# HGRN2 intra-chunk scores: the diagonal and the small decay levels computed in 32x32 blocks on the tensor engine

A Trainium2 kernel in Tile, reviewed for correctness before it was run.

## The reference

~~~python
import jax, jax.numpy as jnp
from jax import lax
import numpy as np
D_MODEL = 1024
BATCH = 1
SEQ = 1024
DEPTH = 1
HG_HEADS = 4
HG_DK = 128
HG_DV = 128
HG_CHUNK = 64
HG_QK_WIDTH = HG_HEADS * HG_DK
HG_V_WIDTH = HG_HEADS * HG_DV
ATT_Q_HEADS = 8
ATT_KV_HEADS = 2
ATT_GROUP = ATT_Q_HEADS // ATT_KV_HEADS
ATT_HEAD_DIM = 64
ATT_Q_WIDTH = ATT_Q_HEADS * ATT_HEAD_DIM
ATT_KV_WIDTH = ATT_KV_HEADS * ATT_HEAD_DIM
WINDOW = 128
ATT_BLOCK = 128
PROJ_SIZES = (HG_QK_WIDTH, HG_QK_WIDTH, HG_V_WIDTH, HG_V_WIDTH,
              ATT_Q_WIDTH, ATT_KV_WIDTH, ATT_KV_WIDTH, D_MODEL, D_MODEL)
PROJ_WIDTH = sum(PROJ_SIZES)
N_GROUPS = 4
EXPERTS_PER_GROUP = 8
N_EXPERTS = N_GROUPS * EXPERTS_PER_GROUP
TOP_K_IN_GROUP = 2
D_EXPERT = 512
MOE_BLOCK = 256
DN_ALPHA = (2.0 * DEPTH) ** 0.25
DN_BETA = (8.0 * DEPTH) ** -0.25
LN_EPS = 1e-5
RMS_EPS = 1e-6
NEG_INF = -1e30
kernel_name = "hybrid_hgrn2_swa_hiermoe_deepnorm"
def layer_norm(x, g, b):
    xf = x.astype(jnp.float32)
    mu = jnp.mean(xf, axis=-1, keepdims=True)
    var = jnp.mean(jnp.square(xf - mu), axis=-1, keepdims=True)
    return ((xf - mu) * lax.rsqrt(var + LN_EPS) * g.astype(jnp.float32) + b.astype(jnp.float32)).astype(x.dtype)
def hgrn2(q, f_logit, inp, g, lb, norm_w):
    B, S, _ = q.shape
    nc = S // HG_CHUNK
    f32 = jnp.float32
    qf = jax.nn.silu(q.astype(f32))
    f = lb + (1.0 - lb) * jax.nn.sigmoid(f_logit.astype(f32))
    logf = jnp.log(f)
    k = 1.0 - f
    def to_chunks(t, d):
        return t.reshape(B, nc, HG_CHUNK, HG_HEADS, d).transpose(1, 0, 3, 2, 4)
    qc = to_chunks(qf, HG_DK)
    kc = to_chunks(k, HG_DK)
    lc = to_chunks(logf, HG_DK)
    vc = to_chunks(inp.astype(f32), HG_DV)
    tri = jnp.tril(jnp.ones((HG_CHUNK, HG_CHUNK), dtype=bool))
    def step(state, xs):
        qb, kb, vb, lb_c = xs
        b = jnp.cumsum(lb_c, axis=2)
        o_inter = jnp.einsum('bhtk,bhkv->bhtv', qb * jnp.exp(b), state)
        diff = b[:, :, :, None, :] - b[:, :, None, :, :]
        decay = jnp.exp(jnp.where(tri[:, :, None], diff, -jnp.inf))
        scores = jnp.einsum('bhtk,bhtsk,bhsk->bhts', qb, decay, kb)
        o_intra = jnp.einsum('bhts,bhsv->bhtv', scores, vb)
        b_last = b[:, :, -1:, :]
        new_state = (jnp.exp(b_last[:, :, 0, :])[..., None] * state
                     + jnp.einsum('bhsk,bhsv->bhkv', kb * jnp.exp(b_last - b), vb))
        return new_state, o_inter + o_intra
    s0 = jnp.zeros((B, HG_HEADS, HG_DK, HG_DV), f32)
    _, o = lax.scan(step, s0, (qc, kc, vc, lc))
    o = o.transpose(1, 0, 3, 2, 4).reshape(B, S, HG_HEADS, HG_DV)
    o = o * lax.rsqrt(jnp.mean(jnp.square(o), axis=-1, keepdims=True) + RMS_EPS) * norm_w.astype(f32)
    o = o * jax.nn.silu(g.astype(f32).reshape(B, S, HG_HEADS, HG_DV))
    return o.reshape(B, S, HG_V_WIDTH).astype(q.dtype)
def sliding_window_attention(q, k, v, sinks):
    B, S, _ = q.shape
    nb = S // ATT_BLOCK
    f32 = jnp.float32
    qb = q.reshape(B, nb, ATT_BLOCK, ATT_KV_HEADS, ATT_GROUP, ATT_HEAD_DIM)
    pad = ((0, 0), (ATT_BLOCK, 0), (0, 0))
    kp = jnp.pad(k, pad).reshape(B, nb + 1, ATT_BLOCK, ATT_KV_HEADS, ATT_HEAD_DIM)
    vp = jnp.pad(v, pad).reshape(B, nb + 1, ATT_BLOCK, ATT_KV_HEADS, ATT_HEAD_DIM)
    kb = jnp.concatenate([kp[:, :-1], kp[:, 1:]], axis=2)
    vb = jnp.concatenate([vp[:, :-1], vp[:, 1:]], axis=2)
    scale = ATT_HEAD_DIM ** -0.5
    scores = jnp.einsum('bnqhgd,bnkhd->bnhgqk', qb, kb).astype(f32) * scale
    dist = (jnp.arange(ATT_BLOCK)[:, None] + ATT_BLOCK - jnp.arange(2 * ATT_BLOCK)[None, :])
    key_pos = jnp.arange(nb)[:, None] * ATT_BLOCK - ATT_BLOCK + jnp.arange(2 * ATT_BLOCK)[None, :]
    valid = ((dist >= 0) & (dist < WINDOW))[None] & (key_pos >= 0)[:, None, :]
    slopes = jnp.exp2(-8.0 * (jnp.arange(ATT_Q_HEADS, dtype=f32) + 1.0) / ATT_Q_HEADS)
    alibi = slopes.reshape(ATT_KV_HEADS, ATT_GROUP, 1, 1) * dist.astype(f32)
    logits = jnp.where(valid[None, :, None, None], scores - alibi, NEG_INF)
    sink_col = jnp.broadcast_to(sinks.astype(f32).reshape(ATT_KV_HEADS, ATT_GROUP, 1, 1),
                                logits.shape[:-1] + (1,))
    probs = jax.nn.softmax(jnp.concatenate([logits, sink_col], axis=-1), axis=-1)[..., :-1]
    out = jnp.einsum('bnhgqk,bnkhd->bnqhgd', probs.astype(v.dtype), vb)
    return out.reshape(B, S, ATT_Q_WIDTH)
def hierarchical_moe(x, w_rg, b_rg, w_re, b_re, w_gate, w_up, w_down):
    B, S, D = x.shape
    T = B * S
    A = T * TOP_K_IN_GROUP
    P = A + N_EXPERTS * MOE_BLOCK
    NB = P // MOE_BLOCK
    f32 = jnp.float32
    xt = x.reshape(T, D)
    glog = (xt @ w_rg + b_rg).astype(f32)
    gprob = jax.nn.softmax(glog, axis=-1)
    gval, gsel = lax.top_k(glog, 1)
    gw = jnp.take_along_axis(gprob, gsel, axis=-1)
    elog = (xt @ w_re + b_re).astype(f32).reshape(T, N_GROUPS, EXPERTS_PER_GROUP)
    elog_sel = jnp.take_along_axis(elog, gsel[:, :, None], axis=1)[:, 0]
    top_v, top_i = lax.top_k(elog_sel, TOP_K_IN_GROUP)
    weights = gw * jax.nn.softmax(top_v, axis=-1)
    expert_id = (gsel * EXPERTS_PER_GROUP + top_i).astype(jnp.int32)
    flat_e = expert_id.reshape(-1)
    flat_tok = jnp.repeat(jnp.arange(T, dtype=jnp.int32), TOP_K_IN_GROUP)
    flat_w = weights.reshape(-1)
    order = jnp.argsort(flat_e)
    se = flat_e[order]
    counts = jnp.bincount(flat_e, length=N_EXPERTS)
    padded = ((counts + MOE_BLOCK - 1) // MOE_BLOCK) * MOE_BLOCK
    start = jnp.cumsum(counts) - counts
    pend = jnp.cumsum(padded)
    pstart = pend - padded
    dest = pstart[se] + (jnp.arange(A) - start[se])
    slot_tok = jnp.zeros((P,), jnp.int32).at[dest].set(flat_tok[order])
    slot_w = jnp.zeros((P,), f32).at[dest].set(flat_w[order])
    block_expert = jnp.clip(jnp.searchsorted(pend, jnp.arange(NB) * MOE_BLOCK, side='right'),
                            0, N_EXPERTS - 1)
    xbuf = xt[slot_tok].reshape(NB, MOE_BLOCK, D)
    def expert_block(args):
        xb, e = args
        h = jax.nn.silu(xb @ w_gate[e]) * (xb @ w_up[e])
        return h @ w_down[e]
    ybuf = lax.map(expert_block, (xbuf, block_expert)).reshape(P, D)
    y = jnp.zeros((T, D), x.dtype).at[slot_tok].add(ybuf * slot_w[:, None].astype(x.dtype))
    return y.reshape(B, S, D)
def setup_inputs(seed: int = 0) -> dict:
    key = jax.random.key(seed)
    ks = jax.random.split(key, 20)
    n = jax.random.normal
    f32 = jnp.float32
    L = DEPTH
    return {
        "x": n(ks[0], (BATCH, SEQ, D_MODEL), f32),
        "lb_logits": 0.1 * n(ks[1], (DEPTH + 1, HG_QK_WIDTH), f32),
        "w_in": n(ks[2], (L, D_MODEL, PROJ_WIDTH), f32) * D_MODEL ** -0.5,
        "hg_norm_w": 1.0 + 0.02 * n(ks[3], (L, HG_DV), f32),
        "sinks": 0.5 * n(ks[4], (L, ATT_Q_HEADS), f32),
        "w_branch_a": n(ks[5], (L, HG_V_WIDTH, D_MODEL), f32) * HG_V_WIDTH ** -0.5,
        "w_branch_b": n(ks[6], (L, ATT_Q_WIDTH, D_MODEL), f32) * ATT_Q_WIDTH ** -0.5,
        "w_out": n(ks[7], (L, D_MODEL, D_MODEL), f32) * (D_MODEL ** -0.5 * DN_BETA),
        "ln1_g": 1.0 + 0.02 * n(ks[8], (L, D_MODEL), f32),
        "ln1_b": 0.02 * n(ks[9], (L, D_MODEL), f32),
        "router_group_w": n(ks[10], (L, D_MODEL, N_GROUPS), f32) * D_MODEL ** -0.5,
        "router_group_b": 0.01 * n(ks[11], (L, N_GROUPS), f32),
        "router_expert_w": n(ks[12], (L, D_MODEL, N_EXPERTS), f32) * D_MODEL ** -0.5,
        "router_expert_b": 0.01 * n(ks[13], (L, N_EXPERTS), f32),
        "w_exp_gate": n(ks[14], (L, N_EXPERTS, D_MODEL, D_EXPERT), f32) * D_MODEL ** -0.5,
        "w_exp_up": n(ks[15], (L, N_EXPERTS, D_MODEL, D_EXPERT), f32) * D_MODEL ** -0.5,
        "w_exp_down": n(ks[16], (L, N_EXPERTS, D_EXPERT, D_MODEL), f32) * (D_EXPERT ** -0.5 * DN_BETA),
        "ln2_g": 1.0 + 0.02 * n(ks[17], (L, D_MODEL), f32),
        "ln2_b": 0.02 * n(ks[18], (L, D_MODEL), f32),
    }
def reference(x, lb_logits, w_in, hg_norm_w, sinks, w_branch_a, w_branch_b, w_out,
              ln1_g, ln1_b, router_group_w, router_group_b, router_expert_w, router_expert_b,
              w_exp_gate, w_exp_up, w_exp_down, ln2_g, ln2_b):
    split_idx = list(np.cumsum(PROJ_SIZES)[:-1])
    lb_all = jnp.cumsum(jax.nn.softmax(lb_logits.astype(jnp.float32), axis=0), axis=0)
    for l in range(DEPTH):
        proj = x @ w_in[l]
        hq, hf, hi, hg, aq, ak, av, ga, gb = jnp.split(proj, split_idx, axis=-1)
        y_a = hgrn2(hq, hf, hi, hg, lb_all[l], hg_norm_w[l]) @ w_branch_a[l]
        y_b = sliding_window_attention(aq, ak, av, sinks[l]) @ w_branch_b[l]
        merged = jax.nn.sigmoid(ga) * y_a + jax.nn.sigmoid(gb) * y_b
        x = layer_norm(DN_ALPHA * x + merged @ w_out[l], ln1_g[l], ln1_b[l])
        moe = hierarchical_moe(x, router_group_w[l], router_group_b[l], router_expert_w[l],
                               router_expert_b[l], w_exp_gate[l], w_exp_up[l], w_exp_down[l])
        x = layer_norm(DN_ALPHA * x + moe, ln2_g[l], ln2_b[l])
    return x
_drawn_inputs = setup_inputs
def setup_inputs(seed=0):
    import zlib
    import numpy as np
    out = dict(_drawn_inputs(seed))
    spreads = {}
    factors = {'lb_logits': 7.395,
     'hg_norm_w': 22.478,
     'sinks': 19.7,
     'router_group_b': 25.445,
     'router_expert_b': 5.706,
     'ln2_g': 8.265,
     'ln2_b': 8.349}
    for name, (base, spread) in spreads.items():
        noise = np.random.default_rng([zlib.crc32(name.encode()), seed]).standard_normal(out[name].shape)
        drawn = base * np.exp(spread * noise) if base else spread * noise
        out[name] = __import__('jax').numpy.asarray(drawn.astype(out[name].dtype))
    for name, factor in factors.items():
        out[name] = (out[name] * factor).astype(out[name].dtype)
    return out
~~~

## The kernel before

This version passed the check below.

Parts that the change does not touch are left out, as marked.

~~~python
import numpy as np
import concourse.bass as bass
import concourse.tile as tile
from concourse import mybir
F32 = mybir.dt.float32
F32R = mybir.dt.float32r
I32 = mybir.dt.int32
AF = mybir.ActivationFunctionType
ALU = mybir.AluOpType
AX = mybir.AxisListType
PSUM = bass.MemoryType.PSUM
DRAM = bass.MemoryType.DRAM
T = 1024
D = 1024
NE = 32
ALPHA = 2.0 ** 0.25
LN_EPS = 1e-5
RMS_EPS = 1e-6
NEG = -1e30
FAR = 2048.0
LAST = (15, 23, 31)
ORDER = tuple(e for e in range(NE) if e not in LAST) + LAST
LEVELS = (64, 32, 16, 8, 4, 2, 1)
def constants():
# ... lines 25 to 32 left out
    parts["slot"] = np.tile(np.arange(128)[None, :], (128, 1))
    parts["low"] = np.tile(np.arange(32)[None, :] - 64, (128, 1))
    parts["group"] = np.tile(np.arange(32)[None, :] // 8 - 64, (128, 1))
# ... lines 36 to 48 left out
CONST, WHERE = constants()
NCORE = WHERE["tok"][1]
class Builder:
    S2 = {"ob", "as", "aph", "apl", "ach", "acl", "oT", "hq", "hk", "hl", "hv", "hg", "hkd", "hkT", "hqb", "hst", "hE", "hS", "hsq", "ho",
          "rxT", "rlT", "hh", "hth", "htl"}
    NQ = 36
    NX = 9
    NRAW = 29
    LA = 3
    def __init__(self, tc, aps):
        self.tc, self.nc, self.a = tc, tc.nc, aps
    def tile(self, shape, dt, tag, bufs, name=None):
# ... lines 61 to 66 left out
        return pool.tile(list(shape), dt, name=name, tag=tag, bufs=bufs)
    def q4(self, shape, dt=F32, name="q4"):
        return self.tile(shape, dt, "q4", self.NQ, name)
    def st2(self, shape=(128, 512)):
        return self.tile(shape, F32, "st2", 4)
    def bank(self, tag, shape=(128, 512)):
        return self.ps.tile(list(shape), F32, name=tag, tag=tag, bufs=self.banks[tag])
# ... lines 74 to 76 left out
    def mm3(self, out, lh, ll, rh, rl, start, stop):
        mm = self.nc.tensor.matmul
        mm(out, lh, rh, start=start, stop=False)
        mm(out, lh, rl, start=False, stop=False)
        mm(out, ll, rh, start=False, stop=stop)
    def c(self, name):
        lo, hi = WHERE[name]
        return self.const[:, lo:hi]
    def warm(self, n):
        if n:
            ps = self.bank("mm")
            for _ in range(n):
                self.nc.tensor.matmul(ps[:, 0:128], self.c("ident"), self.c("ident"), start=True, stop=True)
    WARM = {63: 11, 65: 5, 66: 14, 67: 5}
    def pe_order(self):
# ... lines 92 to 95 left out
    def x4(self, shape=(128, D), dt=F32, name="x4"):
        return self.tile(shape, dt, "x4", self.NX, name)
    def setup(self):
        nc, a = self.nc, self.a
        nc.scalar.preload_act_table_set("natural_log_exp_and_others")
        self.const = self.tile([128, NCORE], F32, "base", 1, "const")
        self.mhalf = self.tile([128, 8], F32, "base", 1, "mhalf")
        nc.vector.memset(self.mhalf, -0.5)
        dr = self.dr
        self.x1d = dr.tile([T, D], F32, name="x1d")
        self.zd = dr.tile([T, D], F32, name="zd")
        self.oad = dr.tile([4, 128, T], F32, name="oad")
        self.obd = dr.tile([4, 128, T], F32, name="obd")
        self.gated = dr.tile([16, 128, T], F32, name="gated")
        self.hq = dr.tile([128, 4, T], F32, name="hqd")
        self.hk = dr.tile([128, 4, T], F32, name="hkd")
        self.hl = dr.tile([128, 4, T], F32, name="hld")
        self.hv = dr.tile([T, 512], F32, name="hvd")
        self.hg = dr.tile([T, 512], F32, name="hgd")
        self.tab = dr.tile([128, 64], F32, name="tab")
    def setup_more(self):
# ... lines 117 to 119 left out
        self.alibi = self.tile([128, hi - lo], F32, "alibi", 1)
        nc.sync.dma_start(self.alibi, a["const"][:, lo:hi])
        self.sink = self.tile([128, 8], F32, "sink", 1)
        nc.sync.dma_start(self.sink, a["sinks"].partition_broadcast(128))
        self.negc = self.tile([128, 1], F32, "negc", 1)
# ... lines 125 to 154 left out
    def proj_T(self, w, ct, half):
        ps = self.bank("mm")
        s = slice(ct * 128, ct * 128 + 128)
        for k in range(8):
# ... lines 159 to 163 left out
    def proj_t(self, w, pair):
        ps = self.bank("mm", (128, 2, 256))
        for i in range(2):
            for k in range(8):
# ... lines 168 to 173 left out
    def run(gen):
        while True:
            try:
                next(gen)
# ... lines 178 to 189 left out
    def att_proj(self):
# ... lines 191 to 230 left out
        self.av = self.tile([128, 8, 2, 2, 64], F32R, "av", 1)
        self.ksh = self.tile([128, 2, 2, 128], F32R, "ksh", 1)
        self.ksl = self.tile([128, 2, 2, 128], F32R, "ksl", 1)
# ... lines 234 to 248 left out
    def attention(self):
        nc = self.nc
        lo, hi = slice(0, 64), slice(64, 128)
        V = {}
        def prep(n):
            o = (n % 2) * 128
            q = self.aq[n // 2]
            qs = self.tile([128, 2, 4, 128], F32R, "aqs", 2)
# ... lines 257 to 268 left out
        def scores(n, g):
# ... lines 270 to 272 left out
            for i in range(4):
                ks = slice(0, 2) if n else slice(cs, cs + 1)
                nc.tensor.matmul(sc[:, i, ks], qs[:, g, i], self.ksh[:, i // 2, ks], start=True, stop=False)
                nc.tensor.matmul(sc[:, i, ks], qs[:, g, i], self.ksl[:, i // 2, ks], start=False, stop=True)
            s = self.tile([128, 4, 128], F32, "as", 2)
            for b in range(2):
                nc.scalar.copy(s[:, 2 * b:2 * b + 2], sc[:, 2 * b:2 * b + 2, cs])
            mask = self.c("lt").bitcast(I32)[:, None, :]
            if n:
                for b in range(2):
                    nc.vector.copy_predicated(s[:, 2 * b:2 * b + 2], mask.to_broadcast([128, 2, 128]), sc[:, 2 * b:2 * b + 2, pv])
            else:
                nc.vector.copy_predicated(s, mask.to_broadcast([128, 4, 128]), self.negc[:, :, None].to_broadcast([128, 4, 128]))
            if g == 1 and n < 7:
                prep(n + 1)
            nc.vector.tensor_add(s, s, self.alibi[:, 512 * g:512 * g + 512].rearrange("p (h k) -> p h k", h=4))
            m = self.tile([128, 4], F32, "am", 2)
            nc.vector.tensor_reduce(m, s, axis=AX.X, op=ALU.max)
            nc.vector.tensor_tensor(m, m, self.sink[:, g::2], op=ALU.max)
            sk = self.tile([128, 4], F32, "ask", 2)
            nc.vector.tensor_sub(sk, self.sink[:, g::2], m)
            nm = self.tile([128, 4], F32, "anm", 2)
            nc.vector.tensor_scalar(nm, m, -1.0, None, op0=ALU.mult)
            nc.scalar.activation(sk, sk, AF.Exp)
            den = self.tile([128, 4], F32, "ad", 2)
            for i in range(4):
                nc.scalar.activation(s[:, i], s[:, i], AF.Exp, bias=nm[:, i:i + 1], accum_out=den[:, i:i + 1])
            nc.vector.tensor_add(den, den, sk)
            nc.vector.reciprocal(den, den)
            nc.vector.tensor_mul(s, s, den[:, :, None].to_broadcast([128, 4, 128]))
            V["s", n, g] = s
        def turn(n, g):
            s = V.pop(("s", n, g))
            pt = self.bank("pa", (128, 4, 128))
            for i in range(4):
                nc.tensor.transpose(pt[:, i], s[:, i], self.c("ident"))
            parts = [self.tile([128, 4, 128], F32R, nm, 2) for nm in ("aph", "apl")]
            self.split(*parts, pt)
            V["p", n, g] = [(n, parts)]
            if n:
                le, gt = (self.c(nm)[:, None, :].to_broadcast([128, 4, 128]) for nm in ("le", "gt"))
                own = [self.tile([128, 4, 128], F32R, nm, 2) for nm in ("ach", "acl")]
                for p, to in zip(parts, own):
                    nc.vector.tensor_mul(to, p.bitcast(F32), le)
                    nc.gpsimd.tensor_mul(p, p.bitcast(F32), gt)
                V["p", n, g] = [(n, own), (n - 1, parts)]
        def values(n, g):
            o_ps = self.bank("pa", (128, 4, 128))
            todo = [(b, p) for b, parts in V.pop(("p", n, g)) for p in parts]
            for j in range(2):
                for k, (b, p) in enumerate(todo):
                    nc.tensor.matmul(o_ps[:, 2 * j:2 * j + 2], self.av[:, b, j], p[:, 2 * j:2 * j + 2],
                                     start=k == 0, stop=k == len(todo) - 1)
            if g == 0:
                V["o", n] = self.tile([128, 4, 128], F32, "oT", 3)
            o = V["o", n][hi if g else lo]
            low = self.tile([128, 4, 128], F32, "ob", 2)[lo]
            nc.scalar.copy(low, o_ps[hi])
            nc.vector.tensor_add(o, o_ps[lo], low)
            if g:
                self.store_T(V.pop(("o", n)), self.obd, n)
        prep(0)
        groups = []
        for n in range(8):
            for g in range(2):
                at = 8 * n + 4 * g
                groups += [(at, lambda n=n, g=g: scores(n, g)), (at + 5.5, lambda n=n, g=g: turn(n, g)),
                           (at + 10.6, lambda n=n, g=g: values(n, g))]
        return [fn for _, fn in sorted(groups, key=lambda t: t[0])]
    def out_T(self, src, dst, n, tag):
        nc = self.nc
        ps = self.bank(tag, (128, 4, 128))
        for k in range(4):
            nc.tensor.transpose(ps[:, k], src[:, k * 128:k * 128 + 128], self.c("ident"))
        t = self.tile([128, 4, 128], F32, "oT", 3)
        nc.scalar.copy(t, ps)
        self.store_T(t, dst, n)
    def store_T(self, t, dst, n):
        self.nc.sync.dma_start(dst.rearrange("k p t -> p k t")[:, :, n * 128:n * 128 + 128], t)
    def hg_consts(self):
        nc, a = self.nc, self.a
        l = self.tile([128, 2, 4], F32, "lbl", 1)
        nc.sync.dma_start(l, a["lb"].rearrange("n (h p) -> p n h", p=128))
        m = self.tile([128, 4], F32, "lbm", 1)
        self.tc.keep_in_program_order(nc.vector.tensor_tensor(m, l[:, 0], l[:, 1], op=ALU.max))
        nc.vector.tensor_sub(l, l, m[:, None, :].to_broadcast([128, 2, 4]))
        nc.scalar.activation(l, l, AF.Exp)
        nc.vector.tensor_add(m, l[:, 0], l[:, 1])
        nc.vector.reciprocal(m, m)
        self.lb = self.tile([128, 4], F32, "lb", 1)
        self.om = self.tile([128, 4], F32, "om", 1)
        nc.vector.tensor_mul(self.lb, l[:, 0], m)
        nc.vector.tensor_scalar(self.om, self.lb, -1.0, 1.0, op0=ALU.mult, op1=ALU.add)
        self.nw = self.tile([128, 128], F32, "base", 1, "nw")
        nc.sync.dma_start(self.nw, a["norm_w"].partition_broadcast(128))
    def stream(self):
        plan = [(self.forget, 512), (self.forget, 768), (self.query, 0), (self.query, 256), (self.value, 1024), (self.value, 1280),
                (self.gate, 1536), (self.gate, 1792), None] + [(self.branch_gate, 2816 + 256 * i) for i in range(8)]
        cols = [p[1] for p in plan if p]
        raws = [self.wload(cols.pop(0)), self.wload(cols.pop(0))]
        w = self.wsplit(raws.pop(0))
        for p in plan:
            if p is None:
                yield None
                continue
            gen = p[0](p[1], w)
            yield next(gen)
            w = self.wsplit(raws.pop(0)) if raws else None
            if cols:
                raws.append(self.wload(cols.pop(0)))
            yield from gen
    def token_rows(self, d, pair, c0):
        return d.rearrange("(n p) c -> p n c", p=128)[:, 2 * pair:2 * pair + 2, c0:c0 + 256]
    def forget(self, c0, w):
        nc = self.nc
        for half in range(2):
            for ct in range(2):
                hd = (c0 - 512) // 128 + ct
                ts = slice(half * 512, half * 512 + 512)
                ps = yield from self.proj_T(w, ct, half)
                e = self.st2()
                nc.scalar.activation(e, ps, AF.Exp, scale=-1.0)
                nc.scalar.activation(e, e, AF.Ln, bias=1.0)
                nc.scalar.activation(e, e, AF.Exp, scale=-1.0)
                nc.vector.tensor_scalar(e, e, self.om[:, hd:hd + 1], self.lb[:, hd:hd + 1], op0=ALU.mult, op1=ALU.add)
                lf = self.st2()
                nc.scalar.activation(lf, e, AF.Ln)
                nc.vector.tensor_scalar(e, e, -1.0, 1.0, op0=ALU.mult, op1=ALU.add)
                nc.sync.dma_start(self.hk[:, hd, ts], e)
                nc.sync.dma_start(self.hl[:, hd, ts], lf)
    def query(self, c0, w):
        for half in range(2):
            for ct in range(2):
                ps = yield from self.proj_T(w, ct, half)
                e = self.silu(ps, (128, 512))
                self.nc.sync.dma_start(self.hq[:, c0 // 128 + ct, half * 512:half * 512 + 512], e)
    def value(self, c0, w):
        for pair in range(4):
            ps = yield from self.proj_t(w, pair)
            e = self.st2((128, 2, 256))
            self.nc.scalar.copy(e, ps)
            self.nc.sync.dma_start(self.token_rows(self.hv, pair, c0 - 1024), e)
    def gate(self, c0, w):
        for pair in range(4):
            ps = yield from self.proj_t(w, pair)
            e = self.silu(ps, (128, 2, 256))
            ev = e.rearrange("p i (h v) -> p (i h) v", v=128)
            self.nc.vector.tensor_mul(ev, ev, self.nw[:, None, :].to_broadcast([128, 4, 128]))
            self.nc.sync.dma_start(self.token_rows(self.hg, pair, c0 - 1536), e)
    def branch_gate(self, c0, w):
        nc = self.nc
        for ct in range(2):
            for half in range(2):
                ps = yield from self.proj_T(w, ct, half)
                e = self.st2()
                nc.scalar.activation(e, ps, AF.Tanh, scale=0.5)
                nc.vector.tensor_scalar(e, e, 0.5, 0.5, op0=ALU.mult, op1=ALU.add)
                nc.sync.dma_start(self.gated[(c0 - 2816) // 128 + ct, :, half * 512:half * 512 + 512], e)
    def silu(self, ps, shape):
        nc = self.nc
        e = self.st2(shape)
        nc.scalar.activation(e, ps, AF.Tanh, scale=0.5)
        nc.vector.tensor_scalar(e, e, 0.5, 0.5, op0=ALU.mult, op1=ALU.add)
        nc.vector.tensor_mul(e, e, ps)
        return e
    def hgrn(self):
        nc = self.nc
        mm = nc.tensor.matmul
        V = {}
        lo, hi = WHERE[f"lev{LEVELS[2]}"][0], WHERE["lev1"][1]
        lev = self.tile([128, hi - lo], F32, "lev", 1)
        nc.sync.dma_start(lev, self.a["const"][:, lo:hi])
        def mask(name):
            m = self.c("ident") if name == 0 else lev[:, WHERE[f"lev{name}"][0] - lo:WHERE[f"lev{name}"][1] - lo]
            return m.bitcast(I32)[:, None, :].to_broadcast([128, 4, 128])
        def load(n):
            t0 = slice(n * 128, n * 128 + 128)
            for nm, src in (("hl", self.hl[:, :, t0]), ("hk", self.hk[:, :, t0]), ("hq", self.hq[:, :, t0]),
                            ("hv", self.hv[t0].rearrange("p (h k) -> p h k", h=4)),
                            ("hg", self.hg[t0].rearrange("p (h k) -> p h k", h=4))):
                V[nm, n] = self.tile([128, 4, 128], F32, nm, 2)
                nc.sync.dma_start(V[nm, n], src)
        def prep_diag(n):
            V["st", n] = self.tile([128, 4, 128], F32, "hst", 1)
            nc.gpsimd.memset(V["st", n], 0.0)
        def diag(n):
            pp = self.bank("pb", (128, 4, 128))
            for hd in range(4):
                mm(pp[:, hd], V["hk", n][:, hd], V["hq", n][:, hd], start=True, stop=True)
            nc.vector.copy_predicated(V["st", n], mask(0), pp)
        def prep_level(n, h):
            q, kT, b = V["hq", n], V["hk", n], V["hl", n]
            ns = 4 * (64 // h)
            def view(t):
                return t.rearrange("p h (s two x) -> p (h s) two x", two=2, x=h)
            e = self.tile([128, 4, 128], F32, "hE", 2)
            ev, bv, qv, kv = view(e), view(b), view(q), view(kT)
            ref = bv[:, :, 0, h - 1:h].to_broadcast([128, ns, h])
            nc.scalar.activation(ev[:, :, 1], bv[:, :, 1], AF.Exp)
            if h > 1:
                nc.vector.tensor_sub(ev[:, :, 0], ref, bv[:, :, 0])
                nc.scalar.activation(ev[:, :, 0], ev[:, :, 0], AF.Exp)
                nc.vector.tensor_mul(ev[:, :, 0], ev[:, :, 0], kv[:, :, 0])
            else:
                nc.gpsimd.tensor_copy(ev[:, :, 0], kv[:, :, 0])
            nc.vector.tensor_mul(ev[:, :, 1], ev[:, :, 1], qv[:, :, 1])
            nc.vector.tensor_add(bv[:, :, 1], bv[:, :, 1], ref)
            V["e", n, h] = e
        def level(n, h):
            e, st = V.pop(("e", n, h)), V["st", n]
            pp = self.bank("pb", (128, 4, 128))
            for hd in range(4):
                if h == 64:
                    mm(pp[0:64, hd, 64:128], e[:, hd, 0:64], e[:, hd, 64:128], start=True, stop=True)
                elif h == 32:
                    mm(pp[0:32, hd, 32:64], e[:, hd, 0:32], e[:, hd, 32:64], start=True, stop=True)
                    mm(pp[64:96, hd, 96:128], e[:, hd, 64:96], e[:, hd, 96:128], start=True, stop=True)
                else:
                    mm(pp[:, hd], e[:, hd], e[:, hd], start=True, stop=True)
            if h == 64:
                nc.scalar.copy(st[0:64, :, 64:128], pp[0:64, :, 64:128])
            elif h == 32:
                nc.scalar.copy(st[0:32, :, 32:64], pp[0:32, :, 32:64])
                nc.scalar.copy(st[64:96, :, 96:128], pp[64:96, :, 96:128])
            else:
                nc.vector.copy_predicated(st, mask(h), pp)
        def prep_decay(n):
            b = V["hl", n]
            kdT = self.tile([128, 4, 128], F32, "hkT", 1)
            for hd in range(4):
                nc.scalar.activation(kdT[:, hd], b[:, hd], AF.Exp, scale=-1.0, bias=b[:, hd, 127:128])
            nc.vector.tensor_mul(kdT, kdT, V["hk", n])
            qb = self.tile([128, 4, 128], F32, "hqb", 1)
            nc.scalar.activation(qb, b, AF.Exp)
            ebl = self.tile([128, 4], F32, "hebl", 2)
            nc.gpsimd.tensor_copy(ebl, qb[:, :, 127])
            nc.vector.tensor_mul(qb, qb, V["hq", n])
            V["d", n] = kdT, qb, ebl
        def decay(n):
            kdT, _, _ = V["d", n]
            kp = self.bank("pb", (128, 4, 128))
            for hd in range(4):
                nc.tensor.transpose(kp[:, hd], kdT[:, hd], self.c("ident"))
            kd = self.tile([128, 4, 128], F32, "hkd", 1)
            nc.scalar.copy(kd, kp)
            V["kd", n] = kd
        def state(n):
            kd, v, ebl = V.pop(("kd", n)), V["hv", n], V["d", n][2]
            sp = self.bank("pb", (128, 4, 128))
            for hd in range(4):
                mm(sp[:, hd], kd[:, hd], v[:, hd], start=True, stop=True)
            S = self.tile([128, 4, 128], F32, "hS", 2)
            if n == 0:
                nc.scalar.copy(S, sp)
            else:
                for hd in range(4):
                    nc.vector.scalar_tensor_tensor(S[:, hd], V["S", n - 1][:, hd], ebl[:, hd:hd + 1], sp[:, hd],
                                                   op0=ALU.mult, op1=ALU.add)
            V["S", n] = S
        def output(n):
            st, v, qb, gt = V.pop(("st", n)), V["hv", n], V["d", n][1], V["hg", n]
            op = self.bank("pb", (128, 4, 128))
            for hd in range(4):
                mm(op[:, hd], st[:, hd], v[:, hd], start=True, stop=n == 0)
                if n:
                    mm(op[:, hd], qb[:, hd], V["S", n - 1][:, hd], start=False, stop=True)
            sq = self.tile([128, 4, 128], F32, "hsq", 1)
            nc.scalar.activation(sq, op, AF.Square)
            ss = self.tile([128, 4], F32, "hss", 2)
            nc.vector.tensor_reduce(ss, sq, axis=AX.X, op=ALU.add)
            self.rsqrt(ss, 1.0 / 128, RMS_EPS)
            o = self.tile([128, 4, 128], F32, "ho", 2)
            for hd in range(4):
                nc.vector.scalar_tensor_tensor(o[:, hd], op[:, hd], ss[:, hd:hd + 1], gt[:, hd], op0=ALU.mult, op1=ALU.mult)
            V["o", n] = o
        def out(n):
            self.out_T(V.pop(("o", n)).rearrange("p h d -> p (h d)"), self.oad, n, "pb")
        none = lambda: None
        groups = []
        for n in range(8):
            at = 11 * n
            groups.append((at, lambda n=n: prep_diag(n), lambda n=n: diag(n)))
            for i, h in enumerate(reversed(LEVELS)):
                pre = lambda n=n, h=h: prep_level(n, h)
                if i == 3 and n < 7:
                    pre = lambda n=n, h=h: (load(n + 1), prep_level(n, h))
                groups.append((at + 1 + i, pre, lambda n=n, h=h: level(n, h)))
            groups.append((at + 8, lambda n=n: prep_decay(n), lambda n=n: decay(n)))
            groups.append((at + 10.5, none, lambda n=n: state(n)))
            groups.append((at + 9.6, none, lambda n=n: output(n)))
            groups.append((at + 13.5, none, lambda n=n: out(n)))
        groups.sort(key=lambda t: t[0])
        load(0)
        ahead = 2
        for _, pre, _ in groups[:ahead]:
            pre()
        def group(i):
            if i + ahead < len(groups):
                groups[i + ahead][1]()
            groups[i][2]()
        return [lambda i=i: group(i) for i in range(len(groups))]
    def rsqrt(self, ap, scale, eps):
        nc = self.nc
        nc.vector.tensor_scalar(ap, ap, scale, eps, op0=ALU.mult, op1=ALU.add)
        nc.gpsimd.tensor_tensor(ap, ap, self.mhalf[:, 0:ap.shape[1]], op=ALU.pow)
    def mixing_loads(self):
        nc = self.nc
        self.stages, self.late_stages = {}, {}
        self.wab, self.ot, self.gates = {}, {}, {}
        wv = [self.a[nm].rearrange("(k p) c -> p k c", p=128) for nm in ("w_a", "w_b")]
        def load_wab(jt, when):
            raw = self.q4([128, 2, 4, 128], name="wab")
            for i in range(2):
                nc.sync.dma_start(raw[:, i], wv[i][:, :, jt * 128:jt * 128 + 128])
            self.at(2 * when, lambda: self.halves(self.wab, jt, raw), True)
        def load_o(b, half, nm, j):
            raw = self.q4([128, 2, 512], name=f"o{nm}")
            d = self.obd if nm == "b" else self.oad
            nc.sync.dma_start(raw, d.rearrange("k p t -> p k t")[:, 2 * j:2 * j + 2, half * 512:half * 512 + 512])
            self.at(2 * b + 2, lambda: self.halves(self.ot, (nm, j), raw))
        def load_gates(half, jt):
            self.gates[jt] = []
            for b in range(2):
                g = self.st2()
                nc.sync.dma_start(g, self.gated[8 * b + jt, :, half * 512:half * 512 + 512])
                self.gates[jt].append(g)
        return load_wab, load_o, load_gates
    def at(self, b, fn, first=False):
        d = self.stages.setdefault(b, [])
        d.insert(0 if first else len(d), fn)
    def halves(self, dst, key, raw, eng=None):
        h, l = self.q4(raw.shape, F32R, "h"), self.q4(raw.shape, F32R, "l")
        self.split(h, l, raw, eng)
        dst[key] = h, l
    def mixing_start(self):
        load_wab, load_o, load_gates = self.loads = self.mixing_loads()
        def first():
            for j in range(4):
                load_o(-2, 0, "ba"[j // 2], j % 2)
        def second():
            for fn in self.stages.pop(-2):
                fn()
            for jt in range(2):
                load_wab(jt, -1)
            load_gates(0, 0)
        def third():
            for fn in self.stages.pop(-2):
                fn()
            load_wab(2, 1)
        return first, second, third
    def mixing(self):
        nc = self.nc
        g1, b1 = self.x4(name="ln1_g"), self.x4(name="ln1_b")
        self.wr = self.tile([128, 8, 36], F32, "wr", 1)
        self.br = self.tile([36, 1], F32, "br", 1)
        def constants():
            for t, name in ((g1, "ln1_g"), (b1, "ln1_b")):
                nc.sync.dma_start(t, self.a[name].partition_broadcast(128))
            nc.sync.dma_start(self.wr, self.a["w_r"].rearrange("(k p) c -> p k c", p=128))
            nc.sync.dma_start(self.br, self.a["b_r"][:, None])
        self.asum = None
        self.table = self.bank("tb", (128, 64))
        self.pa = self.bank("pa")
        self.rank = self.tile([128, 8, 2], F32, "rank", 1)
        self.eid = self.tile([128, 8, 2], F32, "eid", 1)
        self.wt = self.tile([128, 8, 2], F32, "wt", 1)
        wov = self.a["w_out"].rearrange("(k p) c -> p k c", p=128)
        wo, xr, mg, u, before = {}, {}, {}, {}, {}
        wab, ot, gates, stages, halves = self.wab, self.ot, self.gates, self.stages, self.halves
        load_wab, load_o, load_gates = self.loads
        def at(d, b, fn):
            d.setdefault(b, []).append(fn)
        def load_wo(b, p):
            raw = self.q4([128, 2, 512], name="wo")
            c, kp = p // 4, p % 4
            nc.sync.dma_start(raw, wov[:, 2 * kp:2 * kp + 2, c * 512:c * 512 + 512])
            self.at(2 * b + 2, lambda: halves(wo, p, raw, nc.gpsimd))
        def load_xr(i):
            xr[i] = self.x4(name="xr")
            nc.sync.dma_start(xr[i], self.a["x"][i * 128:i * 128 + 128, :])
        def branch(half, jt):
            pss = []
            h, l = wab.pop(jt)
            for b, nm in enumerate("ab"):
                ps = self.bank("mm")
                for k in range(4):
                    oh, ol = ot[nm, k // 2]
                    self.mm3(ps, h[:, b, k], l[:, b, k], oh[:, k % 2], ol[:, k % 2], k == 0, k == 3)
                pss.append(ps)
                if b == 0:
                    yield
            if jt % 2 == 0:
                mg[jt // 2] = self.q4([128, 2, 512], F32R, "mh"), self.q4([128, 2, 512], F32R, "ml")
            def post():
                ga, gb = gates.pop(jt)
                nc.vector.tensor_mul(ga, ga, pss[0])
                nc.vector.tensor_mul(gb, gb, pss[1])
                nc.vector.tensor_add(ga, ga, gb)
                mh, ml = mg[jt // 2]
                self.split(mh[:, jt % 2], ml[:, jt % 2], ga)
            return post
        def project(b, i, c):
            ps = self.bank("mm")
            s = slice((i % 4) * 128, (i % 4) * 128 + 128)
            for k in range(8):
# ... lines 678 to 682 left out
            if c == 0:
                u[i] = self.x4(name="u"), self.tile([128, 2, 6], F32, "lst", 2)
            def post():
# ... lines 686 to 689 left out
                if c == 1:
                    mv = self.stats(st, LN_EPS)
                    self.at(2 * b + 2, lambda: norm(2 * b + 2, i, t, mv), True)
            return post
        def norm(b, i, t, mv):
# ... lines 695 to 733 left out
        while tick < 2 * len(main) or stages or self.late_stages:
# ... lines 735 to 753 left out
            if tick >= 2 * len(main) - 1:
                for _ in range(4 if tick < 2 * len(main) + 1 else 2):
                    self.fetch(True)
    def stats(self, st, eps):
        mv = self.tile([128, 2], F32, "lmv", 2)
# ... lines 759 to 770 left out
    def small(self, n, nm, bufs=1):
        return self.tile([128] + (list(n) if isinstance(n, tuple) else [n]), F32, "r" + nm, bufs)
    BATCHES = ((0, 1), (4, 5, 6, 10, 14)), ((2, 3), (4, 5, 6, 10, 14)), ((4, 5), (2, 3, 4, 6, 7)), ((6, 7), (1, 2, 2, 3, 4))
    def router(self, batch):
        nc, vec, t = self.nc, self.nc.vector, self.small
        V = {}
        low = self.c("low")
        n = len(batch)
        lT = self.tile([36, n, 128], F32, "rlT", 1)
        def turn(i, x1):
            V["xT", i] = []
            for j in range(2):
# ... lines 783 to 785 left out
                xT = self.tile([128, 4, 128], F32, "rxT", 2)
# ... lines 787 to 839 left out
        def place():
# ... lines 841 to 843 left out
            for k in range(n):
                nc.tensor.matmul(rk[:, k], self.c("lt"), asg[:, k], start=True, stop=sums[k] is None)
                if sums[k] is not None:
                    nc.tensor.matmul(rk[:, k], self.c("ones"), sums[k], start=False, stop=True)
            wt = self.wt[:, b0:b0 + n]
            pay = self.x4([128, n, 2, 2, 32], F32, "rpay")
# ... lines 850 to 875 left out
    def slots(self):
# ... lines 877 to 880 left out
        self.gi = self.tile([128, 32], I32, "base", 1, "gi")
        self.tw = self.tile([128, 32], F32, "base", 1, "tw")
# ... lines 883 to 889 left out
        cn = self.pa[:, 416:448]
        nc.tensor.matmul(cn, self.c("ones"), self.asum, start=True, stop=True)
        mx = self.tile([128, 1], F32, "cmx", 1)
        nc.vector.tensor_reduce(mx, cn, axis=AX.X, op=ALU.max)
        self.most = self.tile([128, 1], I32, "base", 1, "cmi")
# ... lines 895 to 939 left out
    DEEP = 8
    def after(self, ins, other, why="order"):
        D_ = mybir.DependencyInfo(mybir.DependencyClass.Sync, mybir.DependencyReason.DATA)
        self.tc.add_manual_dep(getattr(ins, "ins", ins), getattr(other, "ins", other).name, D_, reason=why)
# ... lines 944 to 966 left out
    def turn_h(self, e):
# ... lines 968 to 972 left out
        def post():
            if self.whole(e, "w_d"):
                th, tl = self.tile([128, 4, 128], F32, "hth", 2), None
                nc.scalar.copy(th, ps)
            else:
                th = self.tile([128, 4, 128], F32R, "hth", 2)
                tl = self.tile([128, 4, 128], F32R, "htl", 2)
# ... lines 980 to 987 left out
    def piece(self, e, m, k):
        nc = self.nc
        part = lambda t, *i: None if t is None else t[(slice(None),) + i]
        if m == "w_d":
            th, tl = self.V["hT", e]
            if k == 0:
                self.V["d", e] = self.bank("mm"), self.bank("mm")
            if e == NE - 1:
                if k < 3:
# ... lines 997 to 1006 left out
        if k == 0:
            self.V[m, e] = self.bank("mm")
        ps = self.V[m, e]
        xh, xl = self.V["x", e]
# ... lines 1011 to 1014 left out
        def post():
            if m == "w_g":
                hh = self.tile([128, 512], F32, "hh", 2)
# ... lines 1018 to 1080 left out
    def final(self, first):
# ... lines 1082 to 1093 left out
        def sums(i):
            s = self.tile([128, 1], F32, "fs", 3)
# ... lines 1096 to 1106 left out
    def norm2(self, z, s, then):
        nc, vec = self.nc, self.nc.vector
        m, v = self.tile([128, 1], F32, "fm", 3), self.tile([128, 1], F32, "fv", 3)
# ... lines 1110 to 1124 left out
    def finish(self, e, pss, tw):
        nc = self.nc
        z, s = self.zf[e], self.tile([128, 2], F32, "fs2", 3)
# ... lines 1128 to 1162 left out
    def more(self, e):
        nc = self.nc
        tb = self.tile([128, 2, 1], F32, "otb", 1)
        nc.sync.dma_start(tb, self.tab.rearrange("p (c e) -> p c e", c=2)[:, :, bass.ds(e, 1)])
        ix = self.tile([128, 1], I32, "oix", 1)
# ... lines 1168 to 1179 left out
        for nm in ("w_g", "w_u"):
            ps = self.bank("mm")
            for k in range(8):
                w = self.st2()
# ... lines 1184 to 1186 left out
        hh = self.tile([128, 512], F32, "hh", 2)
# ... lines 1188 to 1192 left out
        hT = self.tile([128, 4, 128], F32, "rxT", 2)
# ... lines 1194 to 1196 left out
        for j in range(2):
            ps = self.bank("mm")
            for k in range(4):
                w = self.st2()
# ... lines 1201 to 1204 left out
    def build(self):
        pool = self.tc.tile_pool
        with pool(name="base", bufs=1) as self.base, pool(name="dr", bufs=1, space=DRAM) as self.dr:
            self.setup()
            self.n2 = 13
            self.banks = {"mm": 3, "sc": 1, "pa": 3}
            with pool(name="sb1", bufs=1, reuse_waits="tile") as self.sb, \
                    pool(name="ps1", bufs=1, space=PSUM, reuse_waits="tile") as self.ps, self.pe_order():
# ... lines 1213 to 1216 left out
            self.n2 = 24
            self.banks = {"mm": 3, "pb": 5}
            with pool(name="sb2", bufs=1, reuse_waits="tile") as self.sb, \
                    pool(name="ps2", bufs=1, space=PSUM, reuse_waits="tile") as self.ps, self.pe_order():
# ... lines 1221 to 1225 left out
            with pool(name="sb3", bufs=1, reuse_waits="tile") as self.sb:
                self.banks = {"mm": 4, "pa": 1, "tb": 1, "pb": 2}
                with pool(name="ps3", bufs=1, space=PSUM, reuse_waits="tile") as self.ps:
                    with self.all_order():
                        self.mixing()
                        self.slots()
                    self.overflow()
                self.banks = {"mm": 4, "pb": 4}
                with pool(name="ps4", bufs=1, space=PSUM, reuse_waits="tile") as self.ps, self.all_order():
                    self.moe()
# ... lines 1236 to 1260 left out
def kernel(**inputs):
# ... lines 1262 to 1265 left out
    aps = {k: nc.dram_tensor(k, v.shape, F32, kind="ExternalInput").ap() for k, v in arr.items()}
    out = nc.dram_tensor("out", (1, T, D), F32, kind="ExternalOutput").ap()
# ... lines 1268 to 1272 left out
~~~

## The change

The diagonal term and the levels with h of 16 or less only use pairs of tokens inside one aligned block of 32, so a full 128x128 product per head computes far more than the mask keeps. A helper `blocks` replaces it with four matmuls per head, each taking 32 columns of both operands and writing one 32x32 block on the diagonal of the PSUM tile. The four outputs sit in different column groups of the array, so the short matmuls can overlap. The predicated copies into the score tile stay as they were.

~~~diff
--- before.py
+++ after.py
@@ -451,15 +451,18 @@
                             ("hv", self.hv[t0].rearrange("p (h k) -> p h k", h=4)),
                             ("hg", self.hg[t0].rearrange("p (h k) -> p h k", h=4))):
                 V[nm, n] = self.tile([128, 4, 128], F32, nm, 2)
                 nc.sync.dma_start(V[nm, n], src)
+        def blocks(out, l, r):
+            for b in range(0, 128, 32):
+                mm(out[b:b + 32, b:b + 32], l[:, b:b + 32], r[:, b:b + 32], start=True, stop=True)
         def prep_diag(n):
             V["st", n] = self.tile([128, 4, 128], F32, "hst", 1)
             nc.gpsimd.memset(V["st", n], 0.0)
         def diag(n):
             pp = self.bank("pb", (128, 4, 128))
             for hd in range(4):
-                mm(pp[:, hd], V["hk", n][:, hd], V["hq", n][:, hd], start=True, stop=True)
+                blocks(pp[:, hd], V["hk", n][:, hd], V["hq", n][:, hd])
             nc.vector.copy_predicated(V["st", n], mask(0), pp)
         def prep_level(n, h):
             q, kT, b = V["hq", n], V["hk", n], V["hl", n]
             ns = 4 * (64 // h)
@@ -487,9 +490,9 @@
                 elif h == 32:
                     mm(pp[0:32, hd, 32:64], e[:, hd, 0:32], e[:, hd, 32:64], start=True, stop=True)
                     mm(pp[64:96, hd, 96:128], e[:, hd, 64:96], e[:, hd, 96:128], start=True, stop=True)
                 else:
-                    mm(pp[:, hd], e[:, hd], e[:, hd], start=True, stop=True)
+                    blocks(pp[:, hd], e[:, hd], e[:, hd])
             if h == 64:
                 nc.scalar.copy(st[0:64, :, 64:128], pp[0:64, :, 64:128])
             elif h == 32:
                 nc.scalar.copy(st[0:32, :, 32:64], pp[0:32, :, 32:64])
~~~

## The check

The check is the build for the chip, then a run in the instruction-level simulator with its race detector on. The run must end, and the outputs must be finite and agree with the reference within bounds. The ways it can end:

A. it passes
B. a data race: two accesses to the same memory (SBUF, PSUM or DRAM) that nothing orders, a PSUM bank conflict among them
C. a semaphore race: a wait that different increments can meet, or an increment or clear that is not ordered with a wait and can change what the wait sees
D. deadlock or hang: instructions wait on each other for ever, whether the build finds the cycle, the simulator stops, or the run times out
E. NaN or inf turns up in an output or on the way
F. wrong values: finite, but they differ from the reference by more than the check allows
G. a read of memory that was never written or still holds another tile's data, or an access out of bounds
H. the build refuses the kernel: no space, an operand or instruction that the hardware rules do not allow, or a check of the builder such as low-precision accumulation
I. the chip stops the program with an error

## The review, before the run

**What the masks need.** `mask(0)` is the identity. Level h pairs the first half of an aligned 2h segment with its second half, so for h of 16, 8, 4, 2 and 1 every kept element lies in a 32-aligned diagonal block. If masked-out lanes had no effect at all, the arithmetic would be unchanged.

**Operands.** `l[:, b:b + 32]` and `r[:, b:b + 32]` keep the full 128-partition contraction. The output `out[b:b + 32, b:b + 32]` has 32 partitions and 32 columns, which matches. Slicing an AP again is legal.

**Start partitions.** The outputs start at 0, 32, 64 and 96. The old h == 32 branch used only 0 and 64. The Trainium skill's TensorE page allows column tiles at all four. A stricter builder rule on 96 is a small risk.

**Accumulation bits.** Every matmul has `start=True, stop=True`, so nothing accumulates. The Trainium skill's PSUM page says a first matmul clears bits over its bank and quadrant, not data. Block b of head 1 therefore leaves the values of block b of head 0 intact.

**Ordering and slots.** Each `pp` is still one `pb` tile of 2 KiB per partition, one bank. Its writers are PE and its reader is VectorE (ScalarE for h == 64 and h == 32), and Tile tracks both. The number of tiles is unchanged. No semaphore is written by hand, and no wait cycle is added.

**What is written against what is read.** This place deserves the least trust. Per tile, `blocks` runs 4 heads x 4 blocks of 32x32, which is 16,384 elements. The tile holds 128 x 512 = 65,536. The other 49,152, three quarters of the bank, get no write from this tile.

The readers did not shrink with the writers. `nc.vector.copy_predicated(V["st", n], mask(0), pp)` and `nc.vector.copy_predicated(st, mask(h), pp)` still name all of `pp`. The predicate decides which destination elements change. The source access pattern still streams every element of the 128x4x128 operand.

For partitions 0 to 31 of head 0, columns 32 to 127 are read but never written. The per-quadrant rule for written bits does not help: those bits decide whether a matmul accumulates or overwrites, and quadrant 0 receives only columns 0 to 31 of each head.

**What lies in those bytes.** At `diag(0)`, the first block product, the `pb` slot comes from a pool opened after the attention pool closed. That earlier pool held `mm`, `sc` and `pa` tiles: 3 + 3 banks, plus `sc`, whose accesses imply 4 x 256 fp32, or 2 banks. That is all 8 banks. The bytes outside the diagonal blocks therefore most likely belong to an earlier tile, and a bank no one wrote would hold NaN. Later `pb` tiles reuse the 5 slots after `kp`, `sp`, `op` or other level tiles, so each has the same stale bytes.

The simulator refuses a read of bytes that still belong to an earlier tile, and nothing fills the gap: there is no memset of `pp` and no full-width matmul.

The neighbouring branches show the needed care. For h == 64 only `pp[0:64, :, 64:128]` is copied, and for h == 32 only the two written rectangles. The matching form here would be one predicated copy per diagonal block.

**Checked and found safe.** `st` is fully cleared by `nc.gpsimd.memset(V["st", n], 0.0)`. `e` is written in both halves by `prep_level`. The `hk` and `hq` loads cover whole tiles. Numerics of the kept elements are the same fp32 products over the same 128 rows.

**How it could still pass.** Passing requires a checker that ignores source lanes whose predicate is zero. Wrong values would need stale data to pass the mask, which the masks exclude. NaN would need such lanes to be counted as values.

Chances: A 8%, B 1%, C 0.5%, D 1%, E 4%, F 1.5%, G 76%, H 7.5%, I 0.5%.

Forecast: G

## The result

The version read memory that it had not written, or went out of bounds.

~~~text
RuntimeError: Attempt to read data for psum tensor pb_3140 (id: 97) accessed memory that's potentially conflicting with
  - pa_2997 (line 73, 
~~~

## The repair

A later version passed the same check. Against the failing version:

~~~diff
--- before.py
+++ after.py
@@ -14,18 +14,19 @@
 D = 1024
 NE = 32
 ALPHA = 2.0 ** 0.25
 LN_EPS = 1e-5
 RMS_EPS = 1e-6
 NEG = -1e30
 FAR = 2048.0
 LAST = (15, 23, 31)
 ORDER = tuple(e for e in range(NE) if e not in LAST) + LAST
+RUNS = [slice(b, b + 32) for b in range(0, 128, 32)]
 LEVELS = (64, 32, 16, 8, 4, 2, 1)
 def constants():
     r = np.arange(128)[:, None]
     c = np.arange(128)[None, :]
     parts = {}
     parts["ident"] = (r == c)
     parts["le"] = (r <= c)
     parts["lt"] = (r < c)
     parts["gt"] = (r > c)
@@ -438,37 +439,41 @@
     def hgrn(self):
         nc = self.nc
         mm = nc.tensor.matmul
         V = {}
         lo, hi = WHERE[f"lev{LEVELS[2]}"][0], WHERE["lev1"][1]
         lev = self.tile([128, hi - lo], F32, "lev", 1)
         nc.sync.dma_start(lev, self.a["const"][:, lo:hi])
         def mask(name):
             m = self.c("ident") if name == 0 else lev[:, WHERE[f"lev{name}"][0] - lo:WHERE[f"lev{name}"][1] - lo]
-            return m.bitcast(I32)[:, None, :].to_broadcast([128, 4, 128])
+            return m.bitcast(I32)
+        def keep(st, name, pp):
+            for b in RUNS:
+                m = mask(name)[b, b][:, None, :].to_broadcast([32, 4, 32])
+                nc.vector.copy_predicated(st[b, :, b], m, pp[b, :, b])
         def load(n):
             t0 = slice(n * 128, n * 128 + 128)
             for nm, src in (("hl", self.hl[:, :, t0]), ("hk", self.hk[:, :, t0]), ("hq", self.hq[:, :, t0]),
                             ("hv", self.hv[t0].rearrange("p (h k) -> p h k", h=4)),
                             ("hg", self.hg[t0].rearrange("p (h k) -> p h k", h=4))):
                 V[nm, n] = self.tile([128, 4, 128], F32, nm, 2)
                 nc.sync.dma_start(V[nm, n], src)
         def blocks(out, l, r):
-            for b in range(0, 128, 32):
-                mm(out[b:b + 32, b:b + 32], l[:, b:b + 32], r[:, b:b + 32], start=True, stop=True)
+            for b in RUNS:
+                mm(out[b, b], l[:, b], r[:, b], start=True, stop=True)
         def prep_diag(n):
             V["st", n] = self.tile([128, 4, 128], F32, "hst", 1)
             nc.gpsimd.memset(V["st", n], 0.0)
         def diag(n):
             pp = self.bank("pb", (128, 4, 128))
             for hd in range(4):
                 blocks(pp[:, hd], V["hk", n][:, hd], V["hq", n][:, hd])
-            nc.vector.copy_predicated(V["st", n], mask(0), pp)
+            keep(V["st", n], 0, pp)
         def prep_level(n, h):
             q, kT, b = V["hq", n], V["hk", n], V["hl", n]
             ns = 4 * (64 // h)
             def view(t):
                 return t.rearrange("p h (s two x) -> p (h s) two x", two=2, x=h)
             e = self.tile([128, 4, 128], F32, "hE", 2)
             ev, bv, qv, kv = view(e), view(b), view(q), view(kT)
             ref = bv[:, :, 0, h - 1:h].to_broadcast([128, ns, h])
             nc.scalar.activation(ev[:, :, 1], bv[:, :, 1], AF.Exp)
@@ -492,19 +497,19 @@
                     mm(pp[64:96, hd, 96:128], e[:, hd, 64:96], e[:, hd, 96:128], start=True, stop=True)
                 else:
                     blocks(pp[:, hd], e[:, hd], e[:, hd])
             if h == 64:
                 nc.scalar.copy(st[0:64, :, 64:128], pp[0:64, :, 64:128])
             elif h == 32:
                 nc.scalar.copy(st[0:32, :, 32:64], pp[0:32, :, 32:64])
                 nc.scalar.copy(st[64:96, :, 96:128], pp[64:96, :, 96:128])
             else:
-                nc.vector.copy_predicated(st, mask(h), pp)
+                keep(st, h, pp)
         def prep_decay(n):
             b = V["hl", n]
             kdT = self.tile([128, 4, 128], F32, "hkT", 1)
             for hd in range(4):
                 nc.scalar.activation(kdT[:, hd], b[:, hd], AF.Exp, scale=-1.0, bias=b[:, hd, 127:128])
             nc.vector.tensor_mul(kdT, kdT, V["hk", n])
             qb = self.tile([128, 4, 128], F32, "hqb", 1)
             nc.scalar.activation(qb, b, AF.Exp)
             ebl = self.tile([128, 4], F32, "hebl", 2)
~~~

## Which parts matter

Each of these was run through the same check:

- only the part of the repair at lines 23 to 23 (from `LEVELS = (64, 32, 16, 8, 4, 2, 1)`) of the failing version: read memory that it had not written, or went out of bounds, as before
- the repair without its part at lines 456 to 457 (from `for b in range(0, 128, 32):`) of the failing version: passed the check
- the repair without its part at lines 465 to 465 (from `nc.vector.copy_predicated(V["st", n], mask(0), pp)`) of the failing version: was refused by the build ("AssertionError: copy_predicated free size mismatch: AP[0] has 512 elements per partition, AP[1] has 128 elements per partition /   line 581, in <lambda>: return [lambda i=i: group(i) for i in range(len(groups))] /   line 580, in group: groups[i][2]()")
- the repair without its part at lines 501 to 501 (from `nc.vector.copy_predicated(st, mask(h), pp)`) of the failing version: was refused by the build ("AssertionError: copy_predicated free size mismatch: AP[0] has 512 elements per partition, AP[1] has 128 elements per partition /   line 581, in <lambda>: return [lambda i=i: group(i) for i in range(len(groups))] /   line 580, in group: groups[i][2]()")

## Why

**The fault.** The change narrowed the writers of a `pb` tile and left its readers at full width. `blocks` issues `mm(out[b:b + 32, b:b + 32], l[:, b:b + 32], r[:, b:b + 32], start=True, stop=True)` for b = 0, 32, 64 and 96. That writes four 32x32 blocks per head. Over four heads this is 4 x 4 x 32 x 32 = 16,384 elements.

The readers are `nc.vector.copy_predicated(V["st", n], mask(0), pp)` in `diag` and `nc.vector.copy_predicated(st, mask(h), pp)` in `level`. Each names all of `pp`, which is 128 x 512 = 65,536 elements. The tile therefore leaves 49,152 of the elements read unwritten. In partitions 0 to 31 these are columns 32 to 127 of every head.

The mask drops those elements from the result, but the operand still covers them. In the version before, `mm(pp[:, hd], ...)` filled every element, so the full read was backed by a full write.

**How the message arises.** `pb` tiles exist only from the second PSUM pool on (`{"mm": 3, "pb": 5}`). The first pool held `{"mm": 3, "sc": 1, "pa": 3}`. The message names a `pa` tile created at line 73, the `return` in `bank`. In the code as printed, the `pa` tiles made before hgrn's `pb` tiles come from attention, for example `turn` and `values`; `mixing` makes its own only later. So a `pb` tile took over bytes last held by a `pa` tile, its matmuls overwrote only the diagonal blocks, and a read of the rest met the old owner. The simulator refuses such a read.

In code order the first read of this kind is the predicated copy in `diag(0)`. The message is cut off and does not say whether `pb_3140` belongs to that call or to a later one.

**What the repair does.** It replaces both predicated copies with `keep`. For each of the four slices in `RUNS`, `keep` runs `nc.vector.copy_predicated(st[b, :, b], m, pp[b, :, b])`. The read is now 4 x 32 x 4 x 32 = 16,384 elements, exactly those that `blocks` wrote.

Nothing needed is lost. The identity and the levels with h of 16 or less keep only pairs inside an aligned block of 32, and the rest of `st` is zero from `prep_diag` or belongs to h = 32 and 64. This cures the fault: the unwritten bytes are no longer read.

**What the parts show.**
- The `RUNS` constant alone leaves the failure as it was.
- The respelling of `blocks` with `RUNS` is not needed; the repair passed without it.
- Leaving either old `copy_predicated` call in place was refused by the build with a size mismatch, 512 against 128 elements per partition. The repair also removed the broadcast from `mask`, so an old call no longer fits. Both calls must change once `mask` has changed.
- Those two refusals do not show separately that each full-width read would trip the simulator. By the code both have the same defect; not run.

Two other cures also fit the evidence: clearing each `pp` before `blocks`, or returning to full-width matmuls in both places. The second is simply the version before. The first is not run.

## On a chip

Probably only the checker objects: the version before had full 128x128 products in the masked-out elements and still agreed with the reference, so in the simulator finite values under a zero predicate do not reach `st`. On a chip the old PSUM contents would be streamed and, if the predicate acts the same way there, dropped. No skill page describes how the chip treats masked-out source elements and no chip run is shown, so this is inference from the code and the earlier pass.

## The review in hindsight

The review named the fault, its lines and its letter. The deciding step was to count both sides of `pp`: 16,384 elements written against 65,536 read, with the remark that "The readers did not shrink with the writers." It then separated the mask from the access pattern: the predicate picks which destination elements change, while the source operand still covers the whole tile.

By adding up the first pool's banks, 3 + 2 + 3 = 8, it concluded that the unwritten bytes most likely belonged to an earlier tile. The message, which names a `pa` tile, agrees.

The comparison with the h == 64 and h == 32 branches, which copy only the written rectangles, also gave the form of the cure: one predicated copy per diagonal block, as in `keep`.

The small doubt about outputs starting at partition 96 is closed by the repaired version, which keeps those outputs and passed.

## What to carry to other kernels

When a change makes a producer write less of a tile, list every reader of that tile and compare the elements each one names with the elements now written. A mask or predicate limits what is stored, not what the source operand reads, so it does not excuse unwritten elements in the simulator. Narrow the reads to the written blocks, and change every reader that shares a helper whose shape changes with it.
